# A change to a kernel

A Trainium2 kernel in Tile. Each change is traced through the code before it is run; then its result is given, and at the end why.

## The inputs

From the reference program:

~~~python
D_MODEL = 1024
BATCH = 1
SEQ = 1024
DEPTH = 1
DSW_GROUPS = ((128, 1), (512, 4), (2048, 16))
N_DSW_GROUPS = 3
DSW_HEADS_PER_GROUP = 4
DSW_HEAD_DIM = 64
DSW_BLOCK = 128
DSW_QKV_WIDTH = N_DSW_GROUPS * DSW_HEADS_PER_GROUP * DSW_HEAD_DIM
DSW_OUT_WIDTH = DSW_HEADS_PER_GROUP * DSW_HEAD_DIM
ROPE_THETA = 10000.0
GDN_HEADS = 8
GDN_HEAD_DIM = 128
GDN_WIDTH = GDN_HEADS * GDN_HEAD_DIM
GDN_CONV = 4
GDN_CHUNK = 64
D_FF = 2816
EPS = 1e-6
IN_WIDTHS = (DSW_QKV_WIDTH, DSW_QKV_WIDTH, DSW_QKV_WIDTH,
             3 * GDN_WIDTH,
             GDN_HEADS, GDN_HEADS,
             GDN_WIDTH,
             D_MODEL, D_MODEL)
D_IN = sum(IN_WIDTHS)
kernel_name = "hybrid_dilated_swa_gated_deltanet_macaron"
_drawn_inputs = setup_inputs
def setup_inputs(seed: int = 0) -> dict:
    key = jax.random.key(seed)
    ks = jax.random.split(key, 20)
    f32 = jnp.float32
    def nrm(k, shape, fan_in):
        return jax.random.normal(k, shape, f32) * (fan_in ** -0.5)
    def gain(k, shape):
        return 1.0 + 0.01 * jax.random.normal(k, shape, f32)
    dt = jnp.exp(jax.random.uniform(ks[9], (DEPTH, GDN_HEADS), f32, np.log(1e-3), np.log(1e-1)))
    return {
        "x": jax.random.normal(ks[0], (BATCH, SEQ, D_MODEL), f32),
        "ffn1_norm": gain(ks[1], (DEPTH, D_MODEL)),
        "ffn1_w_gate": nrm(ks[2], (DEPTH, D_MODEL, D_FF), D_MODEL),
        "ffn1_w_up": nrm(ks[3], (DEPTH, D_MODEL, D_FF), D_MODEL),
        "ffn1_w_down": nrm(ks[4], (DEPTH, D_FF, D_MODEL), D_FF),
        "mix_norm": gain(ks[5], (DEPTH, D_MODEL)),
        "w_in": nrm(ks[6], (DEPTH, D_MODEL, D_IN), D_MODEL),
        "gdn_conv_w": nrm(ks[7], (DEPTH, GDN_CONV, 3 * GDN_WIDTH), GDN_CONV),
        "gdn_a_log": jnp.log(jax.random.uniform(ks[8], (DEPTH, GDN_HEADS), f32, 1.0, 16.0)),
        "gdn_dt_bias": dt + jnp.log(-jnp.expm1(-dt)),
        "gdn_out_norm": gain(ks[10], (DEPTH, GDN_HEAD_DIM)),
        "w_branch_a": nrm(ks[11], (DEPTH, DSW_OUT_WIDTH, D_MODEL), DSW_OUT_WIDTH),
        "w_branch_b": nrm(ks[12], (DEPTH, GDN_WIDTH, D_MODEL), GDN_WIDTH),
        "w_out": nrm(ks[13], (DEPTH, D_MODEL, D_MODEL), D_MODEL),
        "ffn2_norm": gain(ks[14], (DEPTH, D_MODEL)),
        "ffn2_w_gate": nrm(ks[15], (DEPTH, D_MODEL, D_FF), D_MODEL),
        "ffn2_w_up": nrm(ks[16], (DEPTH, D_MODEL, D_FF), D_MODEL),
        "ffn2_w_down": nrm(ks[17], (DEPTH, D_FF, D_MODEL), D_FF),
        "final_norm": gain(ks[18], (D_MODEL,)),
    }
def setup_inputs(seed=0):
    import zlib
    import numpy as np
    out = dict(_drawn_inputs(seed))
    spreads = {}
    factors = {'ffn1_norm': 8.0,
     'mix_norm': 8.0,
     'gdn_out_norm': 8.0,
     'ffn2_norm': 8.0,
     'final_norm': 5.804}
    for name, (base, spread) in spreads.items():
        noise = np.random.default_rng([zlib.crc32(name.encode()), seed]).standard_normal(out[name].shape)
        drawn = base * np.exp(spread * noise) if base else spread * noise
        out[name] = __import__('jax').numpy.asarray(drawn.astype(out[name].dtype))
    for name, factor in factors.items():
        out[name] = (out[name] * factor).astype(out[name].dtype)
    return out
~~~

## The kernel

This version passes the check below. Parts that the changes do not touch are left out, as marked.

~~~python
from contextlib import ExitStack, contextmanager
import numpy as np
import concourse.bass as bass
import concourse.tile as tile
from concourse import mybir
F32 = mybir.dt.float32
F32R = mybir.dt.float32r
I32 = mybir.dt.int32
AF = mybir.ActivationFunctionType
ALU = mybir.AluOpType
AX = mybir.AxisListType
P = 128
T = 1024
D = 1024
DFF = 2816
KT = D // P
NT = T // P
EPS = 1e-6
NEG = -1.0e30
# ... lines 20 to 22 left out
C_LOG, C_GG, C_GA, C_GB = 5376, 5392, 6416, 7440
HEADS = 8
# ... lines 25 to 28 left out
def const_arrays():
# ... lines 30 to 38 left out
    band = (j[None, :] >= i[:, None]) & (j[None, :] <= i[:, None] + P)
    band = np.where(band, 0.0, NEG).astype(np.float32)
    pair = (i[:, None] % 2 == i[None, :] % 2) & (i[None, :] <= i[:, None])
    pair = np.where(pair, 0.0, NEG).astype(np.float32)
    incl = (i[:, None] <= i[None, :]).astype(np.float32)
    strict = (i[:, None] > i[None, :]).astype(np.float32)
    ident = np.eye(P, dtype=np.float32)
# ... lines 46 to 48 left out
    masks = np.concatenate([ident, incl, strict, unit.reshape(P, 256), band, pair], 1)
# ... lines 50 to 52 left out
BANKS = {"mm": 2, "tA": 2, "tM": 2, "tC": 2}
def psum(C, tag):
    return C.pp.tile([P, 512], F32, name=tag, tag=tag, bufs=BANKS[tag])
@contextmanager
def band(C, name):
    saved = C.tc.cur_priority
    C.tc.cur_priority = C.bands[name]
    yield
    C.bands[name] = C.tc.cur_priority
    C.tc.cur_priority = saved
TILES = {"ka": 9, "xp": 2, "U": 2, "Tm": 1, "vb": 1, "g": 1}
def t4(C, tag, dt=F32):
    return C.mx.tile([P, T + (32 if tag == "Tm" else 4)], dt, name=tag, tag=tag, bufs=TILES[tag])
def t4c(C, tag, dt=F32):
    return t4(C, tag, dt)[:, :T].rearrange("p (c t) -> p c t", t=P)
def rsqrt_cols(C, ssq, scale, eps, n, tag):
# ... lines 69 to 72 left out
    nc.vector.tensor_scalar(v, ssq, scale, eps, op0=ALU.mult, op1=ALU.add)
    yi = y.bitcast(I32)
    nc.vector.tensor_scalar(yi, v.bitcast(I32), 1, -1, op0=ALU.logical_shift_right, op1=ALU.bitwise_xor)
    nc.vector.tensor_tensor(out=yi, in0=yi, in1=C.magic[:, :n], op=ALU.add)
    for _ in range(3):
        nc.vector.tensor_tensor(out=t, in0=y, in1=y, op=ALU.mult)
        nc.vector.scalar_tensor_tensor(t, t, -0.5, v, op0=ALU.mult, op1=ALU.mult)
        nc.vector.scalar_tensor_tensor(y, t, 1.5, y, op0=ALU.add, op1=ALU.mult)
    return y, v
def load_w(C, parts, width):
# ... lines 83 to 88 left out
    nc.scalar.copy(H[:, :width], raw[:, :width])
    (nc.gpsimd if C.pool_split else nc.vector).tensor_tensor(out=L[:, :width], in0=raw[:, :width], in1=H[:, :width].bitcast(F32), op=ALU.subtract)
# ... lines 91 to 97 left out
def proj(C, wH, wL, a, tag, kt=KT, xH=None, xL=None, col=None, ps=None, n0=0, n=512):
    nc = C.nc
    xH = C.hH if xH is None else xH
    xL = C.hL if xL is None else xL
    col = a * 512 if col is None else col
    ps = psum(C, tag) if ps is None else ps
# ... lines 104 to 111 left out
    C.nc.vector.tensor_tensor(out=Ld, in0=src, in1=Hd.bitcast(F32), op=ALU.subtract)
def load_gain(C, g):
    gB = C.tp.tile([P, D], F32, name="gB", tag="gB", bufs=1)
    C.nc.sync.dma_start(gB, bass.AP(tensor=g.tensor, offset=g.offset, ap=[[0, P], [1, D]]))
    return gB
def rstd(C, x_t, pool):
    sq = pool.tile([P, D], F32, name="sq", tag="sq", bufs=1)
    ssq = C.tp.tile([P, 1], F32, name="ssq", tag="ssq", bufs=4)
    C.nc.scalar.activation(sq, x_t, AF.Square, accum_out=ssq)
    return rsqrt_cols(C, ssq, 1.0 / D, EPS, 1, "rn")[0]
def make_h(C, x_t, t, gB, pool, bufs, on_dve=False):
# ... lines 123 to 127 left out
    else:
        nc.gpsimd.tensor_tensor(out=xs, in0=x_t, in1=gB, op=ALU.mult)
        r = rstd(C, x_t, pool)
        nc.scalar.activation(xs, xs, AF.Copy, scale=r)
    def turn():
        for q in range(2):
            ps = psum(C, "tA")
            for f in range(4):
                nc.tensor.transpose(ps[:, f * P:f * P + P], xs[:, (q * 4 + f) * P:(q * 4 + f) * P + P], C.ident)
# ... lines 137 to 139 left out
def ff_split(C, src, n=512):
# ... lines 141 to 146 left out
    nc.scalar.copy(h, src)
# ... lines 148 to 157 left out
def ff_store(C, hid, f, a):
# ... lines 159 to 161 left out
    nc.scalar.copy(H, hid)
# ... lines 163 to 166 left out
    return C.ep.tile([P, 512], F32, name="e", tag="e", bufs=13)
def ff_plain(C, W, a, n=512, f0=0):
    nc = C.nc
    acc = [(psum(C, "mm"), psum(C, "tC")) for _ in W]
    for n0 in range(0, 512, n):
        for wpair, pair in zip(W, acc):
# ... lines 173 to 183 left out
def ff_blocks(C):
# ... lines 185 to 190 left out
    for k in range(4):
        r = []
        for kk, ts in ((k, lo), (k, hi), (4 + k, lo), (4 + k, hi)):
            v = ff_e(C)
            nc.vector.tensor_tensor(out=v, in0=hH[:, kk, ts].bitcast(F32), in1=hL[:, kk, ts].bitcast(F32), op=ALU.add)
            r.append(v)
# ... lines 197 to 204 left out
        keep.append(r21)
# ... lines 206 to 211 left out
QUAD_BANKS = ("mm", "tC", "tM")
def ff_pair(C, wg, wu, f0, B):
# ... lines 214 to 216 left out
    for w in (wg, wu):
        raw = ff_raw(C, cols(w, f0 * P, 256), 256)
        A.append([raw[:, q * 4:q * 4 + 4, m * P:m * P + P] for m in (0, 1) for q in (0, 1)])
    left = [{}, {}]
    s3 = [None, None]
    def prepare(n, i):
# ... lines 223 to 225 left out
        elif n == 6:
            s3[i] = C.ep.tile([P, 4, P], F32, name="s3", tag="s3", bufs=3)
            tt(out=s3[i], in0=a11, in1=a21, op=ALU.subtract)
            tt(out=a21, in0=a21, in1=a22, op=ALU.add)
# ... lines 230 to 242 left out
    for n, _, _ in STEPS:
# ... lines 244 to 248 left out
    for n, b, opens in STEPS:
        for i in (0, 1):
            if opens:
                banks[i][b] = psum(C, QUAD_BANKS[b])
# ... lines 253 to 260 left out
            if n == 1:
                p1[i] = ff_e(C)
                nc.scalar.copy(p1[i], ps)
            elif n == 6:
                u2[i] = ff_e(C)
                tt(out=u2[i], in0=ps, in1=p1[i], op=ALU.add)
            elif n == 7:
                u3[i] = ff_e(C)
                tt(out=u3[i], in0=ps, in1=p1[i], op=ALU.add)
                tt(out=u3[i], in0=banks[i][2], in1=u3[i], op=ALU.add)
# ... lines 271 to 282 left out
            elif n == 4:
                tt(out=p1[i], in0=ps, in1=p1[i], op=ALU.add)
# ... lines 285 to 289 left out
            elif n == 3:
                tt(out=u2[i], in0=ps, in1=u2[i], op=ALU.add)
# ... lines 292 to 296 left out
def ff_hidden(C, wg, wu, first=None):
    with C.tc.tile_pool(name="tb", bufs=1, reuse_waits="tile") as C.tb, C.tc.tile_pool(name="ep", bufs=1, reuse_waits="tile") as C.ep:
        if first is None:
# ... lines 300 to 310 left out
def ff_down(C, x_dram, wd, chunks, done):
    nc = C.nc
    acc = C.fp.tile([P, NT, D], F32, name="acc")
    f0 = 0
    def hid_tiles(p, n):
        out = []
        for nm, src in (("H", C.hdH), ("L", C.hdL)):
            v = C.fp.tile([P, 4, 256], F32R, name="hid" + nm, tag="hid" + nm, bufs=4)
            for k in range(n):
                nc.sync.dma_start(v[:, k].bitcast(F32), src[f0 + k][:, p * 256:p * 256 + 256])
            out.append(v)
# ... lines 322 to 325 left out
    def one(ci, t, nh, W, hid):
        n = len(W)
        ps = psum(C, "tC" if t % 2 else "mm")
        m = slice(t % 2 * P, t % 2 * P + P)
        seq = [(hid[x], k, w) for k in range(n) for x, w in ((0, 0), (0, 1), (1, 0))]
        for i, (hx, k, w) in enumerate(seq):
            nc.tensor.matmul(ps, hx[:, k, m], W[k][w], start=i == 0, stop=i == len(seq) - 1)
# ... lines 333 to 335 left out
        else:
            nc.vector.scalar_tensor_tensor(a, ps, 0.5, a, op0=ALU.mult, op1=ALU.add)
    for ci, n in enumerate(chunks):
        if ci < len(chunks) - 1:
            hid = None
            for nh in (0, 1):
                W = wtiles(nh, n)
                if hid is None:
                    hid = [hid_tiles(p, n) for p in range(4)]
                for t in range(NT):
                    one(ci, t, nh, W, hid[t // 2])
        else:
            Ws = [wtiles(0, n), wtiles(1, n)]
            hid = [hid_tiles(p, n) for p in range(4)]
            for t in range(NT):
# ... lines 351 to 353 left out
        if ci == 1:
            for t in range(NT):
                xt = C.fp.tile([P, D], F32, name="xt", tag="xg", bufs=3)
                nc.sync.dma_start(xt, x_dram[t * P:t * P + P])
                nc.vector.tensor_tensor(out=acc[:, t], in0=acc[:, t], in1=xt, op=ALU.add)
        f0 += n
def consts(C, I):
    nc = C.nc
    C.ident = C.cp.tile([P, P], F32, name="ident")
    nc.sync.dma_start(C.ident, I["masks"][:, 0:P])
    C.magic = C.cp.tile([P, 16], I32, name="magic")
    nc.vector.memset(C.magic, 0x5f3759df + 1)
def seq_tokens(t, rows, b, prev=False):
    return t[rows, (b - 1 if prev else b) * P:(b + 1) * P]
def values(C, I, w_in, g):
    nc = C.nc
    n = 272 if g == 0 else 256
    W = []
    V = []
    with band(C, "bulk"):
        k0 = 0
        for nk in ((3, 3, 2) if g == 0 else (4, 4)):
            ks = slice(k0, k0 + nk)
            def part(a, b, nk=nk):
                return lambda r: r[:, :nk * n].rearrange("p (k n) -> p k n", n=n)[:, :, a:b]
            parts = [(part(0, 256), cols(w_in, C_VA + g * 256, 256)[:, ks, :])]
            if g == 0:
                parts.append((part(256, 272), cols(w_in, C_LOG, 16)[:, ks, :]))
            H, L = load_w(C, parts, nk * n)
            W += [(H[:, i * n:i * n + n], L[:, i * n:i * n + n]) for i in range(nk)]
            k0 += nk
        for b in range(NT):
            if g == 0 and b % 4 == 0:
                Vt = t4(C, "ka")[:, :T].rearrange("p (b n) -> p b n", n=256)
            ps = psum(C, "mm")
            for k in range(KT):
                for i, (h, w) in enumerate(((C.hH, 0), (C.hH, 1), (C.hL, 0))):
                    nc.tensor.matmul(ps[:, :n], h[:, k, b * P:b * P + P], W[k][w],
                                     start=k == 0 and i == 0, stop=k == KT - 1 and i == 2)
            if g == 0:
                nc.scalar.copy(Vt[:, b % 4, :], ps[:, :256])
# ... lines 395 to 401 stand in the diff
            V = [None] * NT
            for q in range(2):
                Vt = t4(C, "ka")[:, :T].rearrange("p (b n) -> p b n", n=256)
                if g == 1:
                    src = C.vd[0][q * 512:q * 512 + 512, :].rearrange("(i r) f -> i r f", r=4)
                else:
                    src = C.vd[1].rearrange("(i r) f -> i r f", r=8)[:, q * 4:q * 4 + 4, :]
                nc.sync.dma_start(Vt, src)
                for r in range(4):
                    V[2 * r + q if g == 1 else q * 4 + r] = Vt[:, r, :]
    return V
def decay_cols(C, I):
    nc = C.nc
    n = NT * HEADS
    def col(name, dt=F32):
        return C.mx.tile([P, NT, HEADS], dt, name=name)
    pool = t4(C, "g")
    used = [0]
    def tmp(name, n=NT * HEADS):
        used[0] += n
        v = pool[:, used[0] - n:used[0]]
        return v.rearrange("p (c h) -> p c h", h=HEADS) if name else v
    prm = tmp("prm", 2 * HEADS)
    for i, nm in enumerate(("gdn_dt_bias", "gdn_a_log")):
        src = I[nm]
        nc.sync.dma_start(prm[:, i, :], bass.AP(tensor=src.tensor, offset=src.offset, ap=[[0, P], [1, HEADS]]))
    C.beta = col("beta")
# ... lines 429 to 432 left out
    nc.scalar.activation(e, t, AF.Exp)
    nc.vector.tensor_scalar(w, e, 1.0, None, op0=ALU.add)
# ... lines 435 to 438 left out
    nc.vector.tensor_tensor(out=u, in0=C.logit[:, :, 8:16], in1=prm[:, 0:1, :].to_broadcast([P, NT, HEADS]), op=ALU.add)
# ... lines 440 to 442 left out
    nc.scalar.activation(e2, t2, AF.Exp)
    nc.vector.tensor_scalar(w2, e2, 1.0, None, op0=ALU.add)
    nc.vector.tensor_scalar(t2, w2, -1.0, None, op0=ALU.add)
# ... lines 446 to 449 left out
    nc.vector.tensor_tensor(out=t2, in0=t2, in1=w2, op=ALU.add)
    nc.vector.scalar_tensor_tensor(u, u, 0.0, t2, op0=ALU.max, op1=ALU.add)
    nc.scalar.activation(prm[:, 1, :], prm[:, 1, :], AF.Exp)
    nc.vector.scalar_tensor_tensor(g, u, -1.0, prm[:, 1:2, :].to_broadcast([P, NT, HEADS]), op0=ALU.mult, op1=ALU.mult)
    C.gH, C.gL = col("gH", F32R), col("gL", F32R)
# ... lines 455 to 459 left out
    ps = psum(C, "tA")
    for i, m in enumerate((C.incl, C.strict, ones)):
        nc.tensor.matmul(ps[:, i * n:i * n + n], m, g2, start=True, stop=True)
    ex = C.mx.tile([P, 3, NT, HEADS], F32, name="ex")
    nc.scalar.activation(ex.rearrange("p a c h -> p (a c h)"), ps[:, :3 * n], AF.Exp)
    C.eG, C.eS, C.eGl = ex[:, 0], ex[:, 1], ex[:, 2]
    C.neG = col("neG")
    nc.vector.tensor_scalar(C.neG, C.eG, -1.0, None, op0=ALU.mult)
def rope_tile(C, w_in, c0, g):
    nc = C.nc
    raw, sw, out = t4(C, "xp")[:, :T], t4(C, "vb")[:, :T], t4(C, "ka")[:, :T]
    with band(C, "bulk"):
        H, L = load_w2(C, cols(w_in, c0), KT, P)
        for a in (0, 1):
            ps = proj(C, H, L, a, "mm")
            nc.scalar.copy(raw[:, a * 512:a * 512 + 512], ps)
    with band(C, "att"):
# ... lines 477 to 480 left out
        if g == 0:
            nc.vector.tensor_tensor(out=out, in0=raw, in1=sw, op=ALU.add)
        elif g == 1:
            for n in range(2):
                o = out.rearrange("p (r n i) -> p r n i", r=4, n=2)[:, :, n]
                a, b = [v[:, n * 512:n * 512 + 512].rearrange("p (i r) -> p r i", r=4) for v in (raw, sw)]
                nc.vector.tensor_tensor(out=o, in0=a, in1=b, op=ALU.add)
        else:
            a, b = [v.rearrange("p (i r) -> p r i", r=8) for v in (raw, sw)]
            nc.vector.tensor_tensor(out=out.rearrange("p (r i) -> p r i", r=8), in0=a, in1=b, op=ALU.add)
    return out
def attention_pair(C, w_in, g, hp, V):
    nc = C.nc
    q = rope_tile(C, w_in, C_QA + g * 256 + hp * P, g)
    k = rope_tile(C, w_in, C_KA + g * 256 + hp * P, g)
    with band(C, "att"):
        for b in range(NT):
# ... lines 498 to 534 stand in the diff
                dst = dst[b * P:b * P + P, :]
            elif g == 1:
                r, n = b // 2, b % 2
                dst = dst.rearrange("(i r) f -> r i f", r=4)[r, n * P:n * P + P, :]
            else:
                dst = dst.rearrange("(i r) f -> r i f", r=8)[b]
            nc.sync.dma_start(dst, o)
def combine(C):
    nc = C.nc
    for t in range(NT):
        oc = C.ms.tile([P, 792], F32, name="oc", tag="xs", bufs=2).rearrange("p (g q f) -> p g q f", g=3, q=2)
# ... lines 546 to 554 stand in the diff
        nc.scalar.activation(e, e, AF.Exp, scale=0.125)
        nc.vector.tensor_tensor(out=z, in0=e, in1=l, op=ALU.mult)
        nc.vector.tensor_tensor(out=M, in0=z[:, 0:1], in1=z[:, 1:2], op=ALU.add)
# ... lines 558 to 564 stand in the diff
        yv = y.rearrange("p (q f) -> p q f", q=2)
        nc.vector.tensor_tensor(out=yv, in0=oc[:, 0, :, 0:128], in1=oc[:, 1, :, 0:128], op=ALU.add)
        nc.vector.tensor_tensor(out=yv, in0=yv, in1=oc[:, 2, :, 0:128], op=ALU.add)
# ... lines 568 to 574 stand in the diff
    nc = C.nc
    with band(C, "bulk"):
        H, L = load_w2(C, cols(w_in, c0), KT, P)
        for a in (0, 1):
            pg = proj(C, H, L, a, "mm")
            m = C.ms.tile([P, 512], F32, name="gt", tag="gt", bufs=1)
            nc.scalar.copy(m, pg)
            nc.sync.dma_start(dst[:, a * 512:a * 512 + 512], m)
def gdn_conv(C, w_in, c0, ti, out):
    nc = C.nc
    xp = t4(C, "xp")
    with band(C, "bulk"):
        H, L = load_w2(C, cols(w_in, c0), KT, P)
        nc.gpsimd.memset(xp[:, 0:3], 0.0)
        for a in (0, 1):
            ps = proj(C, H, L, a, "mm")
            nc.scalar.copy(xp[:, 3 + a * 512:3 + a * 512 + 512], ps)
    for q in range(2):
        o = out[:, q * 4:q * 4 + 4, :]
        for i in range(4):
            x = xp[:, i + q * 512:i + q * 512 + 512].rearrange("p (c t) -> p c t", t=P)
            w = C.cw[:, 24 * i + ti:24 * i + ti + 1]
            if i == 0:
                nc.scalar.activation(o, x, AF.Copy, scale=w)
            else:
                nc.vector.scalar_tensor_tensor(o, x, w, o, op0=ALU.mult, op1=ALU.add)
        nc.scalar.activation(o, o, AF.Silu)
def ssq_tokens(C, src, kd, out):
    nc = C.nc
    for q in range(2):
        ps = psum(C, "tA")
# ... lines 606 to 612 stand in the diff
            nc.scalar.copy(kd[:, q * 4:q * 4 + 4, :], v)
def gdn_segments(C, h):
    nc = C.nc
    segs = []
    for q in range(2):
        sg = C.ms.tile([P, 2, 4, P], F32R, name="seg", tag="xs", bufs=2)
        for i, gx in enumerate((C.gH, C.gL)):
            nc.vector.tensor_tensor(out=sg[:, i], in0=C.incl.unsqueeze(1).to_broadcast([P, 4, P]),
                                    in1=gx[:, q * 4:q * 4 + 4, h].bitcast(F32).unsqueeze(2).to_broadcast([P, 4, P]), op=ALU.mult)
        segs.append(sg)
    return segs
def gdn_decay(C, segs):
    nc = C.nc
    Dm = C.tp.tile([P, NT, P], F32, name="Dm", tag="gB", bufs=1)
    for q, sg in enumerate(segs):
        ps = psum(C, "tA")
# ... lines 629 to 631 left out
        nc.scalar.activation(d, ps.rearrange("p (c t) -> p c t", t=P), AF.Exp)
        nc.gpsimd.affine_select(out=d, in_=d, pattern=[[0, 4], [1, P]], compare_op=ALU.is_ge, fill=0.0,
                                base=0, channel_multiplier=-1)
    return Dm
def gdn_inverse_blocks(C, N, h):
    nc = C.nc
    nb, ud = C.nbd[h % 2], C.ud[h % 2]
    for b in range(4):
        dst = bass.AP(tensor=nb.tensor, offset=nb.offset + b * 8192, ap=[[32, 32], [1024, 8], [1, 32]])
        nc.sync.dma_start(dst, N[b * 32:b * 32 + 32, :, b * 32:b * 32 + 32])
    M = t4(C, "Tm")
# ... lines 643 to 650 stand in the diff
    Mh = M[:, :1056].rearrange("p (h r) -> p h r", r=528)
    for i in range(1, 32):
        n = i + 1
        if i < 16:
            mv = Mh[:, :, i:i + 32 * i + 1:32].unsqueeze(2).to_broadcast([P, 2, 4, n])
            v = pr[:, :8 * n].rearrange("p (h x j) -> p h x j", h=2, x=4)
            nc.vector.tensor_tensor(out=v, in0=Th[:, :, :, 0:n], in1=mv, op=ALU.mult)
            nc.vector.tensor_reduce(out=Th[:, :, :, i], in_=v, axis=AX.X, op=ALU.add)
        else:
            mv = M[:, i:i + 32 * i + 1:32].unsqueeze(1).to_broadcast([P, 4, n])
            v = pr[:, :4 * n].rearrange("p (x j) -> p x j", x=4)
            nc.vector.tensor_tensor(out=v, in0=Tx[:, 0:4, 0:n], in1=mv, op=ALU.mult)
            nc.vector.tensor_reduce(out=Tx[:, 0:4, i], in_=v, axis=AX.X, op=ALU.add)
# ... lines 664 to 668 left out
    for b in range(4):
        src = bass.AP(tensor=ud.tensor, offset=ud.offset + b * 8192, ap=[[32, 32], [1024, 8], [1, 32]])
        nc.sync.dma_start(Um[b * 32:b * 32 + 32, :, b * 32:b * 32 + 32], src)
    Tm = t4c(C, "Tm")
    nc.vector.transpose(Tm.rearrange("p c t -> p (c t)"), Um.rearrange("p c t -> p (c t)"))
    return Tm, Um
def gdn_merge(C, N, Tm, Um):
    nc = C.nc
    def rows(ps, n):
        return ps[:, :4 * n].rearrange("p (c t) -> p c t", t=n)
# ... lines 679 to 685 stand in the diff
        nc.vector.tensor_copy(W[hi], ps[hi, :256].rearrange("p (c t) -> p c t", t=32))
    ps = psum(C, "tM")
    for lo, hi in quads:
        for c in range(NT):
            nc.tensor.matmul(ps[hi, c * 32:c * 32 + 32], Um[hi, c, hi], W[hi, c, :], start=True, stop=True)
        nc.vector.tensor_copy(Tm[hi, :, lo], ps[hi, :256].rearrange("p (c t) -> p c t", t=32))
        nc.vector.transpose(Um[lo, :, hi], Tm[hi, :, lo])
    Ws = []
    for q in range(2):
# ... lines 695 to 701 stand in the diff
        ps = psum(C, "tM")
        for c in range(4):
            nc.tensor.matmul(ps[:64, c * 64:c * 64 + 64], Ws[q][64:, c, :], Um[64:, q * 4 + c, 64:], start=True, stop=True)
        nc.scalar.copy(Um[:64, half[q], 64:], rows(ps, 64)[:64])
class Head:
    pass
def gdn_keys(C, w_in, h, Dm):
    nc = C.nc
# ... lines 710 to 716 stand in the diff
        ssq_tokens(C, X.k, X.kd, ssq[:, 0:8])
        X.q = t4c(C, "ka")
# ... lines 719 to 725 stand in the diff
        nc.vector.tensor_tensor(out=s, in0=s, in1=C.beta[:, :, h], op=ALU.mult)
        nc.vector.tensor_tensor(out=X.nk, in0=rs[:, 0:8], in1=sv[:, 0:8], op=ALU.mult)
        nc.vector.tensor_tensor(out=ks, in0=s, in1=C.eS[:, :, h], op=ALU.mult)
        nc.vector.tensor_scalar(X.so, rs[:, 8:16], float(P) ** -0.5, None, op0=ALU.mult)
        nc.vector.tensor_scalar(ns, s, -1.0, None, op0=ALU.mult)
        X.N, X.A = t4c(C, "ka"), t4c(C, "ka")
        for src, dst, sc in ((X.k, X.N, ns), (X.q, X.A, s)):
            for q in range(2):
                ps = psum(C, "tA")
                for i in range(4):
                    c = q * 4 + i
                    nc.tensor.matmul(ps[:, i * P:i * P + P], X.k[:, c, :], src[:, c, :], start=True, stop=True)
                for i in range(4):
                    c = q * 4 + i
                    nc.vector.scalar_tensor_tensor(dst[:, c, :], ps[:, i * P:i * P + P], sc[:, c:c + 1], Dm[:, c, :],
                                                   op0=ALU.mult, op1=ALU.mult)
        nc.gpsimd.tensor_tensor(out=X.kd, in0=X.kd, in1=ks.unsqueeze(2).to_broadcast([P, NT, P]), op=ALU.mult)
    return X
def gdn_inverse(C, X):
    with band(C, f"h{X.h}"):
        Tm, X.U = gdn_inverse_blocks(C, X.N, X.h)
        gdn_merge(C, X.N, Tm, X.U)
def gdn_values(C, w_in, X):
    nc = C.nc
    h = X.h
    with band(C, f"h{h}"):
        vT = C.ms.tile([P, NT, P], F32, name="vT", tag="xs", bufs=2)
        gdn_conv(C, w_in, C_VB + h * P, 16 + h, vT)
        X.vb = t4c(C, "vb")
        for q in range(2):
            ps = psum(C, "tA")
            for c in range(4):
                nc.tensor.transpose(ps[:, c * P:c * P + P], vT[:, q * 4 + c, :], C.ident)
            nc.vector.tensor_tensor(out=X.vb[:, q * 4:q * 4 + 4, :], in0=ps.rearrange("p (c t) -> p c t", t=P),
                                    in1=X.nk[:, q * 4:q * 4 + 4].unsqueeze(2).to_broadcast([P, 4, P]), op=ALU.mult)
def gdn_gate(C, w_in, X):
    nc = C.nc
    h = X.h
    with band(C, "bulk"):
        H, L = load_w2(C, cols(w_in, C_GG + h * P), KT, P)
        X.g = t4(C, "g")[:, :T]
        for a in (0, 1):
            pg = proj(C, H, L, a, "mm")
            nc.scalar.activation(X.g[:, a * 512:a * 512 + 512], pg, AF.Silu)
def gdn_scan(C, X):
# ... lines 771 to 777 stand in the diff
        for c in range(NT):
            if S is None:
                R = X.vb[:, c, :]
            else:
                pk = psum(C, "tC")
                nc.tensor.matmul(pk[:, :P], X.k[:, c, :], S, start=True, stop=True)
                R = sc("R")
                nc.vector.scalar_tensor_tensor(R, pk[:, :P], C.neG[:, c, h:h + 1], X.vb[:, c, :], op0=ALU.mult, op1=ALU.add)
                pq = psum(C, "tC")
                nc.tensor.matmul(pq[:, :P], X.q[:, c, :], S, start=True, stop=True)
                qs = sc("qs")
                nc.scalar.activation(qs, pq[:, :P], AF.Copy, scale=C.eG[:, c, h:h + 1])
            pv = psum(C, "tC")
            nc.tensor.matmul(pv[:, :P], X.U[:, c, :], R, start=True, stop=True)
            v2 = sc("v2")
            nc.vector.tensor_copy(v2, pv[:, :P])
            if c < NT - 1:
                pS = psum(C, "tC")
                nc.tensor.matmul(pS[:, :P], X.kd[:, c, :], v2, start=True, stop=True)
                Sn = sc("S")
                if S is None:
                    nc.vector.tensor_copy(Sn, pS[:, :P])
                else:
                    nc.vector.scalar_tensor_tensor(Sn, S, C.eGl[:, c, h:h + 1], pS[:, :P], op0=ALU.mult, op1=ALU.add)
            po = psum(C, "tC")
            nc.tensor.matmul(po[:, :P], X.A[:, c, :], v2, start=True, stop=True)
            if S is None:
                nc.vector.tensor_copy(o[:, c, :], po[:, :P])
            else:
# ... lines 807 to 815 stand in the diff
        nc.vector.tensor_tensor(out=so2[:, 0], in0=so2[:, 0], in1=so2[:, 1], op=ALU.mult)
        ro, _ = rsqrt_cols(C, so2[:, 0], 1.0 / P, EPS, NT, "ro")
        nc.vector.tensor_tensor(out=ro, in0=ro, in1=X.so, op=ALU.mult)
        nc.vector.tensor_tensor(out=o, in0=o, in1=ro.unsqueeze(2).to_broadcast([P, NT, P]), op=ALU.mult)
        for q in range(2):
            ps = psum(C, "tC")
            for c in range(4):
                nc.tensor.transpose(ps[:, c * P:c * P + P], o[:, q * 4 + c, :], C.ident)
            sl = slice(q * 512, q * 512 + 512)
            nc.vector.scalar_tensor_tensor(X.g[:, sl], ps, C.gon, X.g[:, sl], op0=ALU.mult, op1=ALU.mult)
        nc.sync.dma_start(C.ybd[h], X.g)
def gdn_consts(C, I):
    nc = C.nc
    m = C.mx.tile([P, 896], F32, name="masks")
    nc.sync.dma_start(m, I["masks"][:, P:P + 896])
    c0 = 0
    for n, w in (("incl", P), ("strict", P), ("unit", 2 * P), ("band", 2 * P), ("pair", P)):
        setattr(C, n, m[:, c0:c0 + w])
        c0 += w
    C.strictR = C.mx.tile([P, P], F32R, name="strictR")
    nc.vector.tensor_copy(C.strictR, C.strict)
    raw = C.ms.tile([P, D], F32, name="xs", tag="xs", bufs=2)
    src = I["gdn_conv_w"]
    nc.sync.dma_start(raw[:96, :P], bass.AP(tensor=src.tensor, offset=src.offset, ap=[[P, 96], [1, P]]))
    ps = psum(C, "tA")
    nc.tensor.transpose(ps[:, :96], raw[:96, :P], C.ident[:96, :96])
    C.cw = C.mx.tile([P, 96], F32, name="cw")
    nc.vector.tensor_copy(C.cw, ps[:, :96])
    C.gon = C.mx.tile([P, 1], F32, name="gon")
    src = I["gdn_out_norm"]
    nc.sync.dma_start(C.gon, bass.AP(tensor=src.tensor, offset=src.offset, ap=[[1, P], [1, 1]]))
def mixer(C, tc, I):
    nc = C.nc
    w_in = I["w_in"]
    base = tc.cur_priority
    C.bands = {"att": base, "bulk": base + 400000}
    for h in range(HEADS):
        C.bands[f"h{h}"] = base + 100000 + 20000 * h
    gates = [(C_GA + f * P, C.sgad[f]) for f in range(8)] + [(C_GB + f * P, C.sgbd[f]) for f in range(8)]
    def fill(n):
        for _ in range(n):
            if gates:
                gate_tile(C, w_in, *gates.pop(0))
    def decay(h, n=0):
        with band(C, f"h{h}"):
            segs = gdn_segments(C, h)
        fill(n)
        with band(C, "bulk"):
            return gdn_decay(C, segs)
    with tc.tile_pool(name="mx", bufs=1, reuse_waits="tile") as C.mx:
        C.logit = C.mx.tile([P, NT, 16], F32, name="logit")
        with band(C, "att"):
            gdn_consts(C, I)
            rope = [t4(C, tag)[:, :T] for tag in ("U", "Tm")]
# ... lines 870 to 902 stand in the diff
    nc = C.nc
    late = []
    with tc.tile_pool(name="mp", bufs=1, reuse_waits="tile") as mp:
        mH = mp.tile([P, 8, 512], F32R, name="mH")
        mL = mp.tile([P, 8, 512], F32R, name="mL")
        yaH, yaL = [mH[:, i:i + 4, :].rearrange("p (k t) n -> p k (t n)", t=2) for i in (0, 4)]
        for a in (0, 1):
            ya = C.ms.tile([P, 2, 512], F32, name="yal", tag="xs", bufs=2)
            ts = slice(a * 512, a * 512 + 512)
            nc.sync.dma_start(ya, C.yad[:, :, ts])
# ... lines 913 to 915 left out
        for f in range(8):
            if f % 4 == 0:
                H, L = load_w2(C, I["w_branch_a"][:, f * P:f * P + 512].rearrange("(k p) n -> p k n", p=P), 2, 512)
            w = slice(f % 4 * P, f % 4 * P + P)
            for a in (0, 1):
                pa = proj(C, H[:, :, w], L[:, :, w], a, "tC" if a else "mm", kt=2, xH=yaH, xL=yaL)
                nc.scalar.copy(branch_a(f, a), pa)
# ... lines 923 to 925 left out
        for a in (0, 1):
            ts = slice(a * 512, a * 512 + 512)
            for f in range(8):
# ... lines 929 to 932 left out
                H, L = load_w2(C, cols(I["w_branch_b"], f * P), KT, P)
                pb = proj(C, H, L, a, "tC" if f % 2 else "mm")
                nc.vector.tensor_tensor(out=sg[:, 0], in0=sg[:, 0], in1=branch_a(f, a), op=ALU.mult)
                nc.vector.tensor_tensor(out=sg[:, 1], in0=sg[:, 1], in1=pb, op=ALU.mult)
                nc.vector.tensor_tensor(out=sg[:, 0], in0=sg[:, 0], in1=sg[:, 1], op=ALU.add)
# ... lines 938 to 941 left out
            for nh in (0, 1):
                W = []
                for k2 in range(0, 8, 2):
                    H, L = load_w2(C, I["w_out"][k2 * P:k2 * P + 256, nh * 512:nh * 512 + 512].rearrange("(k p) n -> p k n", p=P), 2, 512)
                    W += [(H[:, 0], L[:, 0]), (H[:, 1], L[:, 1])]
                for t in range(4):
                    ps = psum(C, "tC" if t % 2 else "mm")
                    m = slice(t * P, t * P + P)
                    seq = [(mx, k, w) for k in range(8) for mx, w in ((mH, 0), (mH, 1), (mL, 0))]
                    for i, (mx, k, w) in enumerate(seq):
                        nc.tensor.matmul(ps, mx[:, k, m], W[k][w], start=i == 0, stop=i == len(seq) - 1)
                    xs = x2[:, a * 4 + t, nh * 512:nh * 512 + 512]
                    nc.vector.tensor_tensor(out=xs, in0=xs, in1=ps, op=ALU.add)
                    if nh == 1:
                        nc.sync.dma_start(C.x2d[(a * 4 + t) * P:(a * 4 + t) * P + P, :], x2[:, a * 4 + t])
                        late.append(make_h(C, x2[:, a * 4 + t, :], a * 4 + t, gB2, mp, 3))
# ... lines 958 to 961 left out
def open_pools(C, tc, st):
    C.nc = tc.nc
    C.tc = tc
    C.pool_split = False
    C.cp = st.enter_context(tc.tile_pool(name="cp", bufs=1))
    C.hp = st.enter_context(tc.tile_pool(name="hp", bufs=1))
    C.tp = st.enter_context(tc.tile_pool(name="tp", bufs=2))
    C.pp = st.enter_context(tc.tile_pool(name="pp", bufs=1, space=bass.MemoryType.PSUM))
    C.dp = st.enter_context(tc.tile_pool(name="dp", bufs=1, space=bass.MemoryType.DRAM))
    C.hH = C.hp.tile([P, KT, T], F32R, name="hH")
    C.hL = C.hp.tile([P, KT, T], F32R, name="hL")
    C.x1d = C.dp.tile([T, D], F32, name="x1d")
    C.x2d = C.dp.tile([T, D], F32, name="x2d")
    C.hdH = [C.dp.tile([P, T], F32, name=f"hdH{f}") for f in range(NF)]
    C.hdL = [C.dp.tile([P, T], F32, name=f"hdL{f}") for f in range(NF)]
    C.od = [C.dp.tile([T, 2, 132], F32, name=f"od{g}") for g in range(3)]
    C.vd = [C.dp.tile([T, 256], F32, name=f"vd{g}") for g in (1, 2)]
    C.yad = C.dp.tile([P, 2, T], F32, name="yad")
    C.sgad = [C.dp.tile([P, T], F32, name=f"sgad{f}") for f in range(8)]
    C.sgbd = [C.dp.tile([P, T], F32, name=f"sgbd{f}") for f in range(8)]
    C.ybd = [C.dp.tile([P, T], F32, name=f"ybd{f}") for f in range(8)]
    C.nbd = [C.dp.tile([32, 1024], F32, name=f"nbd{f}") for f in range(2)]
    C.ud = [C.dp.tile([32, 1024], F32, name=f"ud{f}") for f in range(2)]
def layer(tc, I, out):
    C = Kern()
    nc = tc.nc
    def pool(name):
        return tc.tile_pool(name=name, bufs=1, reuse_waits="tile")
    with ExitStack() as st:
        open_pools(C, tc, st)
        with pool("wp") as C.wp:
            with pool("s1") as sp:
                xs = [sp.tile([P, D], F32, name="xin", tag="xin", bufs=8) for _ in range(NT)]
                nc.sync.dma_start(xs[0], I["x"][0:P])
                gB = load_gain(C, I["ffn1_norm"])
                consts(C, I)
                for t in range(NT):
                    if t:
                        nc.sync.dma_start(xs[t], I["x"][t * P:t * P + P])
                    make_h(C, xs[t], t, gB, sp, 8, t % 2 == 0)()
                    if t == 1:
                        W = [ff_tiles(C, I[w], 0) for w in ("ffn1_w_gate", "ffn1_w_up")]
            ff_hidden(C, I["ffn1_w_gate"], I["ffn1_w_up"], list(zip(*W)))
            gm = load_gain(C, I["mix_norm"])
            with pool("f1") as C.fp:
                late = []
                def done1(t, x):
                    nc.sync.dma_start(C.x1d[t * P:t * P + P, :], x)
                    late.append(make_h(C, x, t, gm, C.fp, 3))
                    if t:
                        late.pop(0)()
                ff_down(C, I["x"], I["ffn1_w_down"], CHUNKS1, done1)
                for turn in late:
                    turn()
        with pool("wp2") as C.wp, pool("ms") as C.ms:
            C.pool_split = True
            mixer(C, tc, I)
            C.pool_split = False
            with pool("x2") as xp2:
                x2 = xp2.tile([P, NT, D], F32, name="x2")
                gB2 = load_gain(C, I["ffn2_norm"])
                merge_out(C, tc, I, x2, gB2)
        with pool("wp3") as C.wp:
            ff_hidden(C, I["ffn2_w_gate"], I["ffn2_w_up"])
            with pool("f2") as C.fp:
                gF = load_gain(C, I["final_norm"])
                def done2(t, x):
# ... lines 1029 to 1031 left out
                    nc.scalar.activation(y[:, :512], y[:, :512], AF.Copy, scale=r)
# ... lines 1033 to 1035 left out
                ff_down(C, C.x2d, I["ffn2_w_down"], CHUNKS2, done2)
_INS = ["x", "ffn1_norm", "ffn1_w_gate", "ffn1_w_up", "ffn1_w_down", "mix_norm", "w_in", "gdn_conv_w",
# ... lines 1038 to 1057 left out
~~~

## The check

Each version is built for the chip and then run in the instruction-level simulator with its race detector on. The run must end, and the outputs must be finite and agree with the reference within bounds. A version can fail by a data race, a semaphore race, a deadlock, NaN or inf, wrong values, a read of memory that it has not written, or a refusal by the build. The simulator fills memory that was never written with NaN and refuses most reads of bytes that still belong to an earlier tile. Tile gives a tile its slot at its first write; tiles of one tag take their slots in the order in which the code first writes them, while other ready work may be reordered; a deadlock over slots is found when the kernel is built. The race detector takes semaphore waits and drains, with what follows from them, as order. Queue order serves between TensorE's matmuls and transposes, except in the row-tile case below; on another engine it does not order a compute instruction's write after an earlier compute instruction's read, whatever the distance. It also counts as data races, when nothing orders them, two engines on one PSUM bank and 32-partition quadrant, reads included; two matmuls from different row tiles of one tiling mode into one bank and quadrant; and two Pool instructions in which different Q7 cores both read or both write the same 16 partitions, the cores being counted from each operand's start partition. A wait on an engine's compute instruction covers its earlier compute instructions. Most reads of SBUF or PSUM bytes last written under another tensor's name are refused, padding included.

## Change 1, to the kernel above

~~~diff
--- before.py
+++ after.py
@@ -395,7 +395,7 @@
                 nc.vector.tensor_copy(C.logit[:, b, :], ps[:, 256:272])
                 V.append(Vt[:, b % 4, :])
             else:
-                v = C.mx.tile([P, 256], F32, name="vs", tag="sc", bufs=7)
+                v = C.at.tile([P, 256], F32, name="vs", tag="vs", bufs=2)
                 nc.scalar.copy(v, ps[:, :256])
                 nc.sync.dma_start(C.vd[g - 1][b * P:b * P + P, :], v)
         if g:
@@ -498,37 +498,36 @@
             prev = (g == 0 and b > 0) or (g == 1 and b % 2 == 1)
             nk = 256 if prev else P
             mask = C.pair if g == 2 else (C.band if prev else C.band[:, P:])
-            o = C.mx.tile([P, 132], F32, name="o", tag="o", bufs=3)
-            nm = C.mx.tile([P, 2], F32, name="nm", tag="nm", bufs=3)
-            Ps = []
+            nj = nk // P
+            o = C.at.tile([P, 132], F32, name="o", tag="o", bufs=3)
+            nm = C.at.tile([P, 2], F32, name="nm", tag="nm", bufs=3)
+            s = C.at.tile([P, 2, 256], F32, name="s", tag="s", bufs=3)
+            ps = psum(C, "tC").rearrange("p (h n) -> p h n", n=256)
             for h in range(2):
                 rows = slice(h * 64, h * 64 + 64)
-                ps = psum(C, "tC")
-                nc.tensor.matmul(ps[:, :nk], seq_tokens(q, rows, b), seq_tokens(k, rows, b, prev),
+                nc.tensor.matmul(ps[:, h, :nk], seq_tokens(q, rows, b), seq_tokens(k, rows, b, prev),
                                  start=True, stop=True)
-                s = C.mx.tile([P, 256], F32, name="s", tag="sc", bufs=7)
-                nc.vector.tensor_tensor_reduce(s[:, :nk], ps[:, :nk], mask, 1.0, NEG, op0=ALU.add, op1=ALU.max,
+            for h in range(2):
+                nc.vector.tensor_tensor_reduce(s[:, h, :nk], ps[:, h, :nk], mask, 1.0, NEG, op0=ALU.add, op1=ALU.max,
                                                accum_out=o[:, 128 + h:129 + h])
-                Ps.append(s)
             nc.vector.tensor_scalar(nm, o[:, 128:130], -0.125, None, op0=ALU.mult)
+            for h in range(2):
+                nc.scalar.activation(s[:, h, :nk], s[:, h, :nk], AF.Exp, bias=nm[:, h:h + 1], scale=0.125,
+                                     accum_out=o[:, 130 + h:131 + h])
+            pt = psum(C, "tM")
+            for h in range(2):
+                for j in range(nj):
+                    c = (h * nj + j) * P
+                    nc.tensor.transpose(pt[:, c:c + P], s[:, h, j * P:j * P + P], C.ident)
+            pT = C.at.tile([P, 512], F32, name="pT", tag="pT", bufs=2)
+            nc.vector.tensor_copy(pT[:, :2 * nk], pt[:, :2 * nk])
             po = psum(C, "tA")
             for h in range(2):
-                s = Ps[h]
-                nc.scalar.activation(s[:, :nk], s[:, :nk], AF.Exp, bias=nm[:, h:h + 1], scale=0.125,
-                                     accum_out=o[:, 130 + h:131 + h])
-                pt = psum(C, "tM")
-                for j in range(nk // P):
-                    nc.tensor.transpose(pt[:, j * P:j * P + P], s[:, j * P:j * P + P], C.ident)
-                pT = C.mx.tile([P, 256], F32, name="pT", tag="sc", bufs=7)
-                if h % 2:
-                    nc.vector.tensor_copy(pT[:, :nk], pt[:, :nk])
-                else:
-                    nc.scalar.copy(pT[:, :nk], pt[:, :nk])
-                for j in range(nk // P):
+                for j in range(nj):
                     vb = b - 1 + j if prev else b
                     c = hp * P + h * 64
-                    nc.tensor.matmul(po[:, h * 64:h * 64 + 64], pT[:, j * P:j * P + P], V[vb][:, c:c + 64],
-                                     start=j == 0, stop=j == nk // P - 1)
+                    nc.tensor.matmul(po[:, h * 64:h * 64 + 64], pT[:, (h * nj + j) * P:(h * nj + j) * P + P],
+                                     V[vb][:, c:c + 64], start=j == 0, stop=j == nj - 1)
             nc.scalar.copy(o[:, :P], po[:, :P])
             dst = C.od[g][:, hp, :]
             if g == 0:
@@ -546,9 +545,9 @@
         for g in range(3):
             nc.sync.dma_start(oc[:, g], C.od[g][t * P:t * P + P])
         m, l = oc[:, :, :, 128:130], oc[:, :, :, 130:132]
-        M = C.mx.tile([P, 1, 2, 2], F32, name="cM", tag="cM", bufs=2)
-        e = C.mx.tile([P, 3, 2, 2], F32, name="ce", tag="ce", bufs=2)
-        z = C.mx.tile([P, 3, 2, 2], F32, name="cz", tag="cz", bufs=2)
+        M = C.gd.tile([P, 1, 2, 2], F32, name="cM", tag="cM", bufs=2)
+        e = C.gd.tile([P, 3, 2, 2], F32, name="ce", tag="ce", bufs=2)
+        z = C.gd.tile([P, 3, 2, 2], F32, name="cz", tag="cz", bufs=2)
         nc.vector.tensor_tensor(out=M, in0=m[:, 0:1], in1=m[:, 1:2], op=ALU.max)
         nc.vector.tensor_tensor(out=M, in0=M, in1=m[:, 2:3], op=ALU.max)
         nc.vector.tensor_tensor(out=e, in0=m, in1=M.to_broadcast([P, 3, 2, 2]), op=ALU.subtract)
@@ -558,7 +557,7 @@
         nc.vector.tensor_tensor(out=M, in0=M, in1=z[:, 2:3], op=ALU.add)
         nc.vector.reciprocal(M, M)
         nc.vector.tensor_tensor(out=e, in0=e, in1=M.to_broadcast([P, 3, 2, 2]), op=ALU.mult)
-        y = C.mx.tile([P, 256], F32, name="cy", tag="sc", bufs=7)
+        y = C.gd.tile([P, 256], F32, name="cy", tag="cy", bufs=2)
         for q in range(2):
             ov = oc[:, :, q, 0:128].rearrange("p g (h d) -> p g h d", d=64)
             nc.vector.tensor_tensor(out=ov, in0=ov, in1=e[:, :, q, :].unsqueeze(3).to_broadcast([P, 3, 2, 64]), op=ALU.mult)
@@ -568,7 +567,7 @@
         ps = psum(C, "tA")
         for f in range(2):
             nc.tensor.transpose(ps[:, f * P:f * P + P], y[:, f * P:f * P + P], C.ident)
-        yT = C.mx.tile([P, 2, P], F32, name="yT", tag="sc", bufs=7)
+        yT = C.gd.tile([P, 2, P], F32, name="yT", tag="cy", bufs=2)
         nc.scalar.copy(yT, ps[:, :256].rearrange("p (f t) -> p f t", t=P))
         nc.sync.dma_start(C.yad[:, :, t * P:t * P + P], yT)
 def gate_tile(C, w_in, c0, dst):
@@ -606,7 +605,7 @@
         for c in range(4):
             nc.tensor.transpose(ps[:, c * P:c * P + P], src[:, q * 4 + c, :], C.ident)
         v = ps.rearrange("p (c t) -> p c t", t=P)
-        sq = C.mx.tile([P, 4, P], F32, name="sq", tag="sq", bufs=1)
+        sq = C.gd.tile([P, 4, P], F32, name="sq", tag="sq", bufs=1)
         nc.scalar.activation(sq, v, AF.Square)
         nc.vector.tensor_reduce(out=out[:, q * 4:q * 4 + 4], in_=sq, axis=AX.X, op=ALU.add)
         if kd is not None:
@@ -643,8 +642,8 @@
     for g in range(4):
         nc.sync.dma_start(M[g * 32:g * 32 + 32, :T], nb)
     nc.vector.memset(M[:, 0:T:33], 1.0)
-    Tb = C.mx.tile([P, 288], F32, name="fsT", tag="fsT", bufs=1)
-    pr = C.mx.tile([P, 128], F32, name="fsP", tag="fsP", bufs=1)
+    Tb = C.gd.tile([P, 288], F32, name="fsT", tag="fsT", bufs=1)
+    pr = C.gd.tile([P, 128], F32, name="fsP", tag="fsP", bufs=1)
     Tx = Tb[:, :256].rearrange("p (x i) -> p x i", i=32)
     nc.gpsimd.tensor_copy(Tb[:, :256], C.unit)
     Th = Tb.rearrange("p (h r) -> p h r", r=144)[:, :, :128].rearrange("p h (x i) -> p h x i", i=32)
@@ -679,7 +678,7 @@
     half = (slice(0, 4), slice(4, 8))
     quads = [(slice(b, b + 32), slice(b + 32, b + 64)) for b in (0, 64)]
     ps = psum(C, "tM")
-    W = C.mx.tile([P, NT, 32], F32, name="W", tag="W", bufs=2)
+    W = C.gd.tile([P, NT, 32], F32, name="W", tag="W", bufs=2)
     for lo, hi in quads:
         for c in range(NT):
             nc.tensor.matmul(ps[hi, c * 32:c * 32 + 32], N[lo, c, hi], Tm[lo, c, lo], start=True, stop=True)
@@ -695,7 +694,7 @@
         ps = psum(C, "tM")
         for c in range(4):
             nc.tensor.matmul(ps[64:, c * 64:c * 64 + 64], N[:64, q * 4 + c, 64:], Tm[:64, q * 4 + c, :64], start=True, stop=True)
-        W = C.mx.tile([P, 4, 64], F32, name="W", tag="W", bufs=2)
+        W = C.gd.tile([P, 4, 64], F32, name="W", tag="W", bufs=2)
         nc.vector.tensor_copy(W[64:], rows(ps, 64)[64:])
         Ws.append(W)
     for q in range(2):
@@ -710,7 +709,7 @@
     X = Head()
     X.h = h
     with band(C, f"h{h}"):
-        ssq = C.mx.tile([P, 16], F32, name="gssq", tag="gssq", bufs=2)
+        ssq = C.gd.tile([P, 16], F32, name="gssq", tag="gssq", bufs=2)
         X.k = t4c(C, "ka")
         gdn_conv(C, w_in, C_KB + h * P, 8 + h, X.k)
         X.kd = t4c(C, "ka")
@@ -719,7 +718,7 @@
         gdn_conv(C, w_in, C_QB + h * P, h, X.q)
         ssq_tokens(C, X.q, None, ssq[:, 8:16])
         rs, sv = rsqrt_cols(C, ssq, 1.0, EPS, 16, "rg")
-        cl = C.mx.tile([P, 5, NT], F32, name="cl", tag="cl", bufs=2)
+        cl = C.gd.tile([P, 5, NT], F32, name="cl", tag="cl", bufs=2)
         s, X.nk, ks, X.so = cl[:, 0], cl[:, 1], cl[:, 2], cl[:, 3]
         ns = cl[:, 4]
         nc.vector.tensor_tensor(out=s, in0=rs[:, 0:8], in1=rs[:, 0:8], op=ALU.mult)
@@ -771,7 +770,7 @@
     nc = C.nc
     h = X.h
     def sc(name):
-        return C.mx.tile([P, 256], F32, name=name, tag="sc", bufs=7)[:, :P]
+        return C.gd.tile([P, P], F32, name=name, tag="sc", bufs=9)
     with band(C, f"h{h}"):
         S = None
         o = X.vb
@@ -807,9 +806,9 @@
                 nc.vector.tensor_tensor(out=o[:, c, :], in0=po[:, :P], in1=qs, op=ALU.add)
             if c < NT - 1:
                 S = Sn
-        so2 = C.mx.tile([P, 2, NT], F32, name="so2", tag="so2", bufs=2)
+        so2 = C.gd.tile([P, 2, NT], F32, name="so2", tag="so2", bufs=2)
         for q in range(2):
-            sq = C.mx.tile([P, 4, P], F32, name="sq", tag="sq", bufs=1)
+            sq = C.gd.tile([P, 4, P], F32, name="sq", tag="sq", bufs=1)
             nc.scalar.activation(sq, o[:, q * 4:q * 4 + 4, :], AF.Square)
             nc.vector.tensor_reduce(out=so2[:, 0, q * 4:q * 4 + 4], in_=sq, axis=AX.X, op=ALU.add)
         nc.vector.tensor_tensor(out=so2[:, 1], in0=X.so, in1=X.so, op=ALU.mult)
@@ -870,33 +869,35 @@
             for i in range(2):
                 nc.sync.dma_start(rope[i], I["rope"][:, i * T:i * T + T])
             C.cosT, C.sinT = rope
-        n = 0
-        for g in range(3):
-            V = values(C, I, w_in, g)
-            if g == 0:
-                with band(C, "att"):
-                    decay_cols(C, I)
-            for hp in range(2):
-                attention_pair(C, w_in, g, hp, V)
-                fill(FILL[0][n])
-                n += 1
-        X = gdn_keys(C, w_in, 0, decay(0))
-        with band(C, "att"):
-            combine(C)
-        gdn_inverse(C, X)
-        gdn_values(C, w_in, X)
-        for h in range(HEADS):
-            Y = None
-            if h < HEADS - 1:
-                Y = gdn_keys(C, w_in, h + 1, decay(h + 1, FILL[1][h]))
-            gdn_gate(C, w_in, X)
-            if h == HEADS - 1:
-                fill(len(gates))
-            gdn_scan(C, X)
-            if Y is not None:
-                gdn_inverse(C, Y)
-                gdn_values(C, w_in, Y)
-            X = Y
+        with tc.tile_pool(name="at", bufs=1, reuse_waits="tile") as C.at:
+            n = 0
+            for g in range(3):
+                V = values(C, I, w_in, g)
+                if g == 0:
+                    with band(C, "att"):
+                        decay_cols(C, I)
+                for hp in range(2):
+                    attention_pair(C, w_in, g, hp, V)
+                    fill(FILL[0][n])
+                    n += 1
+        with tc.tile_pool(name="gd", bufs=1, reuse_waits="tile") as C.gd:
+            X = gdn_keys(C, w_in, 0, decay(0))
+            with band(C, "att"):
+                combine(C)
+            gdn_inverse(C, X)
+            gdn_values(C, w_in, X)
+            for h in range(HEADS):
+                Y = None
+                if h < HEADS - 1:
+                    Y = gdn_keys(C, w_in, h + 1, decay(h + 1, FILL[1][h]))
+                gdn_gate(C, w_in, X)
+                if h == HEADS - 1:
+                    fill(len(gates))
+                gdn_scan(C, X)
+                if Y is not None:
+                    gdn_inverse(C, Y)
+                    gdn_values(C, w_in, Y)
+                X = Y
     tc.cur_priority = base + 800000
 FILL = ((0, 0, 0, 0, 0, 2), (1, 1, 1, 1, 1, 1, 2))
 def merge_out(C, tc, I, x2, gB2):
~~~

### Trace

1. The hunks, in order.
- `values`: staging tile `v` moves from `C.mx` tag "sc" (7 bufs) to new pool `C.at`, tag "vs", 2 bufs, [P,256].
- `attention_pair`: `o`, `nm` move to `C.at`. One `s` [P,2,256] (3 bufs) replaces two. One "tC" PSUM tile viewed [P,2,256] takes both heads' score matmuls. One "tM" tile takes all transposes. One `pT` [P,512] (2 bufs), one VectorE copy.
- `combine`: `M`, `e`, `z` move to `C.gd`; `y` and `yT` share new tag "cy", 2 bufs.
- `ssq_tokens`, `gdn_inverse_blocks`, `gdn_merge`, `gdn_keys`: `sq`, `Tb`, `pr`, `W`, `ssq`, `cl` move to `C.gd`, same shapes and bufs.
- `gdn_scan`: "sc" becomes [P,128], 9 bufs, in `C.gd`; `so2`, `sq` move to `C.gd`.
- `mixer`: pool "at" wraps the attention loop, pool "gd" wraps the rest.

2. The score matmuls. `psum(C, "tC")` gives `[P, 512]` F32, 2048 bytes per partition, one bank. After `rearrange("p (h n) -> p h n", n=256)`, head 0 owns columns 0..255 and head 1 columns 256..511 of that bank.
- g=0, b=0: `prev` false, nk=128. h=0 writes columns 0..127, h=1 columns 256..383.
- g=0, b=3: nk=256. h=0 writes 0..255, h=1 256..511.
- g=2, b=7: nk=128, as in the first trip.
All in bounds. The stationary operand `seq_tokens(q, rows, b)` has 128 columns, so each matmul writes all 128 partitions, all four quadrants.

3. Does the second `start=True` spoil head 0's scores? The Trainium skill, "PSUM — Partial Sum Buffer", states that `first_mm` clears the written-bits of the bank, not the data. Each matmul has `start=True, stop=True`, nothing accumulates afterwards, so head 0's values stay.

4. Which row tiles do these two matmuls use? `rows = slice(h * 64, h * 64 + 64)`, and `seq_tokens` returns `t[rows, ...]` for both `q` and `k`. h=0 reads partitions 0..63, h=1 partitions 64..127, K=64 for both. The Trainium skill, "TensorE: Matmul & The Clock Gate", states that the row of the tile position follows the operands' start partition in SBUF, and that matmuls in distinct row groups run concurrently. So h=0 is row tile 0 and h=1 is row tile 64, in the same 64-row, 128-column mode.

5. Is anything between them? The loop is
`for h in range(2): ... nc.tensor.matmul(ps[:, h, :nk], seq_tokens(q, rows, b), seq_tokens(k, rows, b, prev), start=True, stop=True)`.
Before the change `ps = psum(C, "tC")` stood inside the h loop, so each row tile had its own tile, and a reused slot carried a wait on the earlier reader. That line has left the loop. The `tensor_tensor_reduce` calls now come after both matmuls, so no other engine's access to the bank sits between them. Both matmuls read the same `q` and `k` tiles and write disjoint columns, so no data dependency joins them. Tile gives these two TensorE instructions queue order only, and the check does not accept queue order across row tiles of one tiling mode in one bank and quadrant. Two matmuls from row tiles 0 and 64 write one bank, all four quadrants, without a wait. This occurs already at g=0, hp=0, b=0, and on each of the 48 trips: a PSUM bank conflict.

6. Compare with `gdn_merge`, which also writes one bank from several row tiles. `ps[hi, ...]` with `N[lo, c, hi]`: row tile 0 writes partitions 32..63, row tile 64 writes 96..127. Different quadrants, so that pattern is no cover for step 5, where quadrants coincide.

7. Readers of `ps`. Both `tensor_tensor_reduce` calls run on VectorE, one PSUM input each, `mask` from SBUF of width nk (`C.band` 256, `C.band[:, P:]` 128, `C.pair` 128). They read `ps[:, h, :nk]`, exactly what step 2 wrote. `accum_out` fills `o[:, 128]`, `o[:, 129]` before `tensor_scalar(nm, o[:, 128:130], ...)`.

8. Transposes and `pT`. `c = (h * nj + j) * P`. nj=1: c=0,128, copy `[:, :256]`. nj=2: c=0,128,256,384, copy `[:, :512]`. Every copied column is written. Inputs `s[:, h, j*P:j*P+P]` lie inside `s[:, h, :nk]` and span 128 partitions, a single row tile. Only VectorE reads `pt`. The `po` matmuls read `pT` at the same offsets `(h * nj + j) * P`, with K=128. Head 0's group ends at `stop=j == nj - 1` before head 1's `start`, so the bit clear falls on a finished sum. `o[:, :P]`, `128:130`, `130:132` are all written before the DMA of 132 columns.

9. Slots in "at". Per trip one each of `o`, `nm`, `s`, `pT`; none is held past its trip. `v` is written, sent to `C.vd`, released; 2 bufs only limit overlap. `V`, `q`, `k` stay in `C.mx` through `t4`. The printed lines of `decay_cols` and `gate_tile` use `C.mx` and `C.ms`, not `C.gd`; lines 429 to 459 are partly left out, and the diff does not alter them.

10. t=0: `y` takes slot 0, the transposes read it, `yT` takes slot 1. t=1: `y` needs a free slot, and slot 0 is freed once the t=0 transposes finish; `yT` needs a free slot, freed by the t=1 transposes or by the DMA to `C.yad`. At t=7 the same. `y` of trip t+1 comes behind trip t's transposes and trip t's `nc.scalar.copy(yT, ...)`, and these need nothing of trip t+1. No cycle. Both shapes are 1024 bytes.

11. Tag "sc" in `gdn_scan`. Per chunk `R`, `qs`, `v2`, `Sn`, plus the old `S`: five live at most, under 9. All uses are 128 wide, as the old `[:, :P]` slice was.

12. Space per partition. Removed from `mx`: "sc" 7168, `sq` 2048, `W` 2048, `fsT` 1152, `fsP` 512, `o` 1584, small tiles: about 14.5 KiB. Pool "at": `vs` 2048, `o` 1584, `nm` 24, `s` 6144, `pT` 4096 = 13896. Pool "gd": "sc" 4608, "cy" 2048, `sq` 2048, `W` 2048, 1152, 512, small tiles, about 13 KiB. The two pools do not overlap in scope, so the peak does not grow. PSUM stays at 2+2+2+2 = 8 banks.

13. Reuse of "at" bytes by "gd". Both pools carry `reuse_waits="tile"`. First accesses in "gd" are writes: `activation(sq, ...)`, `tensor_copy(Tb[:, :256], C.unit)`, `out=M`. `Th` views `Tb` at columns 0..127 and 144..271, and columns 256..271 lie past the copy of `C.unit`. In the i<16 loop `Th[:, :, :, 0:n]` for h=1, x=3 starts at 144+96=240 and reads at most 16 columns, 240..255; it writes column 240+i, at most 255. The read stays in written bytes. Lines 664 to 668 are left out.

14. Weighing. No build refusal shows in steps 7 to 12: shapes match, slots suffice, space does not grow. The one fault found is step 5, present on every schedule because it depends on the absence of a wait, and met at the first attention block, before any "gd" tile is used. The forecast is a data race: score matmuls from row tiles 0 and 64 into one "tC" bank. The remaining doubt is whether the builder adds a wait of its own between the two.

Verdict before the run: it fails with a data race (chance of passing: 7 in 100).

### Result

The version failed with a data race.

~~~text
PsumBankConflict: PSUM bank conflict (core 0): PE WRITE(tC_6358) and the earlier PE WRITE(tC_6358) both use PSUM bank 4, partitions 0-31, and nothing orders them: the earlier instruction is PE instruction #3594 and engine PE is only synchronized with PE instructions through #3564. PSUM collision: two Tensor Engine matmuls from different row tiles (stationary operands at SBUF partitions 0 and 64, tiling mode 64x128) write the same PSUM bank quadrant (partitions 0-127 and 0-127) without ordering. The PE array runs different row tiles of one tiling mode concurrently; on trn2 this is NRT error 1004 (PSUM_COLLISION) at 4 or more fp32 columns per matmul and silently wrong sums at 1-2 columns.
Prior Instruction I-6359 :  PE Matmult wait:S[DVE_49]>=865 out=[dt.float32@tC_6358_set:[[512, 128], [1, 128]]] in=[dt.float32@ka_6289_set:[[1028, 64], [1, 128]], dt.float32@ka_6221_set:[[1028, 64], [1, 128]]] start_tensor_calc=True stop_tensor_calc=True tile_size=(64, 128) tile_position=(0, 0) 
Current Instruction I-6360 :  PE Matmult out=[dt.float32@tC_6358_set+256:[[512, 128], [1, 128]]] in=[dt.float32@ka_6289_set+65792:[[1028, 64], [1, 128]], dt.float32@ka_6221_set+65792:[[1028, 64], [1, 128]]] start_tensor_calc=True stop_tensor_calc=True tile_size=(64, 128) tile_position=(64, 0)  update:S[PE_49]+=7
~~~

## Trying a fix

Step 5 found this: I-6359 at `tile_position=(0, 0)` and I-6360 at `(64, 0)` are the two heads' score matmuls into `tC_6358`, PSUM bank 4. A separate `psum(C, "tC")` tile per head supplies the missing bank separation; the merged `s`, `pt`, `pT` and both pools stay.

~~~diff
--- before.py
+++ after.py
@@ -503,11 +503,10 @@
             nm = C.at.tile([P, 2], F32, name="nm", tag="nm", bufs=3)
             s = C.at.tile([P, 2, 256], F32, name="s", tag="s", bufs=3)
-            ps = psum(C, "tC").rearrange("p (h n) -> p h n", n=256)
             for h in range(2):
                 rows = slice(h * 64, h * 64 + 64)
-                nc.tensor.matmul(ps[:, h, :nk], seq_tokens(q, rows, b), seq_tokens(k, rows, b, prev),
+                ps = psum(C, "tC")
+                nc.tensor.matmul(ps[:, :nk], seq_tokens(q, rows, b), seq_tokens(k, rows, b, prev),
                                  start=True, stop=True)
-            for h in range(2):
-                nc.vector.tensor_tensor_reduce(s[:, h, :nk], ps[:, h, :nk], mask, 1.0, NEG, op0=ALU.add, op1=ALU.max,
+                nc.vector.tensor_tensor_reduce(s[:, h, :nk], ps[:, :nk], mask, 1.0, NEG, op0=ALU.add, op1=ALU.max,
                                                accum_out=o[:, 128 + h:129 + h])
             nc.vector.tensor_scalar(nm, o[:, 128:130], -0.125, None, op0=ALU.mult)
~~~

The two heads' tiles are live in different banks, and the next trip's matmul into a reused slot waits for that slot's `tensor_tensor_reduce`, hence for its matmul. The PSUM total stays at eight banks, with two "tC" slots as before. The transposes and `po` matmuls span 128 rows. The remaining risk is a fault that the first one hid, in the hand-over of bytes from pool "at" to pool "gd" or in left-out lines; it looks small. Chance of passing: 85 in 100.

The patched version passed the check.

The run confirms that a "tC" tile per head removes the reported conflict and that no second fault shows in this check; the patched version was not run on a chip. The patch cures the fault. It gives up the single score bank shared by both heads and puts `tensor_tensor_reduce` back in the matmul loop, a move that the run does not prove necessary. The merged `s`, `pt` and `pT` and both pools stay.

## Why change 1 failed

The deciding rule, stated in the message, is that matmuls from different row tiles of one tiling mode run concurrently, so queue order does not protect one bank and quadrant. In the earlier kernel each score matmul had its own "tC" tile: another bank, or a slot reused after its reader.

A chip would be harmed: the Trainium skill, "PSUM — Partial Sum Buffer", reports error 1004 for such writes at 4 or more fp32 columns; this version on a chip: not run.

The trace in hindsight. Steps 4 and 5 decided it, and they hold. One sum in step 12 is low: the tiles removed from `mx` come to 14512 bytes plus 824 bytes of small tiles, 15336 bytes or about 15 KiB rather than 14.5 KiB; the conclusion that the peak does not grow stands. The doubt in step 14 is settled: the builder added no wait, as I-6360 has none. The failing version was built, which bears out steps 9 to 12 on slots and space, and the patched version keeps those tiles and pools and passes. Step 9 rested partly on left-out lines of `decay_cols`, and step 13 on left-out lines of `gdn_inverse_blocks`. No second fault showed.

To carry over. When a change packs several matmul outputs into one PSUM tile, check the start partition of each matmul's SBUF operands. Matmuls from different row tiles of one tiling mode that write the same bank and quadrant with no wait or explicit drain between them conflict, even where their columns are disjoint. A separate PSUM tile for each row tile avoids this, since two live tiles never share a bank.
